# A change to a kernel

A Trainium2 kernel in raw Bass. Each change is traced through the code before it is run; then its result is given, and at the end why.

## The inputs

From the reference program:

~~~python
D_MODEL = 1024
BATCH = 1
SEQ = 256
DEPTH = 1
HEAD_DIM = 64
POOL_WIDTH = D_MODEL // 4
POOL_WINDOWS = (2, 4, 8, 16)
POOL_GROUPS = len(POOL_WINDOWS)
POOL_GROUP_DIM = POOL_WIDTH // POOL_GROUPS
ATTN_WIDTH = D_MODEL - POOL_WIDTH
ATTN_HEADS = ATTN_WIDTH // HEAD_DIM
DILATION_CFG = ((128, 1), (512, 4), (2048, 16))
N_DIL = len(DILATION_CFG)
HEADS_PER_DIL = ATTN_HEADS // N_DIL
ATTN_OUT_WIDTH = HEADS_PER_DIL * HEAD_DIM
IN_PROJ_WIDTH = POOL_WIDTH + 3 * ATTN_WIDTH
OUT_PROJ_WIDTH = POOL_WIDTH + ATTN_OUT_WIDTH
ROT_DIM = HEAD_DIM // 4
ROPE_THETA = 500000.0
D_FF = 11 * D_MODEL // 4
CONV_WIDTH = 3
BLOCK = 128
NORM_EPS = 1e-6
N_MOD = 6
DEPTH_2 = 2
ROPE_THETA_2 = 10000.0
Q_BLOCK = 128
A_HEADS = 8
A_HEAD_DIM = 64
IDX_HEADS = 8
IDX_DIM = 64
DSA_TOPK_MAX = 256
B_HEADS = 8
B_HEAD_DIM = 64
MOBA_BLOCK = 256
MOBA_TOPK = 3
MOBA_Q_CHUNK = 16
EVEN_IN_COLS = int(sum(EVEN_COLS))
EVEN_SPLITS = tuple(int(c) for c in np.cumsum(EVEN_COLS)[:-1])
C_HEADS = 16
def setup_inputs(seed=0):
    out = dict(first_inputs(seed))
    for name, value in second_inputs(seed + 1).items():
        if name != "x":
            out[name + "_2"] = value
    return out
def setup_inputs(seed=0):
    import zlib
    import numpy as np
    out = dict(_drawn_inputs(seed))
    spreads = {}
    factors = {'b_pool': 3.189,
     'conv_b': 4.742,
     'attn_norm_2': 3.709,
     'ffn_norm_2': 8.0,
     'final_norm_2': 2.838,
     'mla_q_norm_2': 8.0,
     'mla_kv_norm_2': 8.0,
     'peer_w_q_2': 3.669,
     'peer_sub_keys_2': 3.68,
     'peer_u_2': 4.106,
     'peer_v_2': 3.675}
    for name, (base, spread) in spreads.items():
        noise = np.random.default_rng([zlib.crc32(name.encode()), seed]).standard_normal(out[name].shape)
        drawn = base * np.exp(spread * noise) if base else spread * noise
        out[name] = __import__('jax').numpy.asarray(drawn.astype(out[name].dtype))
    for name, factor in factors.items():
        out[name] = (out[name] * factor).astype(out[name].dtype)
    return out
~~~

## The kernel

This version passes the check below. Parts that the changes do not touch are left out, as marked.

~~~python
import numpy as np
import concourse.bass as bass
from concourse import mybir
from contextlib import ExitStack
F32 = mybir.dt.float32
U32 = mybir.dt.uint32
I32 = mybir.dt.int32
ALU = mybir.AluOpType
ACT = mybir.ActivationFunctionType
AX = mybir.AxisListType
D = 1024
NEG = -1.0e30
# ... lines 13 to 15 left out
NG = 16
NW = 6
# ... lines 18 to 20 left out
PROJ = {
    "win": (D, [(512 * i, 512) for i in range(5)]),
    "dn": (D_FF, [(0, 512)]),
    "hyi": (D, [(0, 512), (512, 128), (640, 512), (1152, 72), (1224, 512), (1736, 512), (2248, 512)]),
    "hyo": (D, [(0, 512), (512, 512)]),
    "mli": (D, [(0, 512), (512, 512), (1024, 32)]),
    "muq": (768, [(512 * i, 512) for i in range(3)]),
    "mkv": (256, [(512 * i, 512) for i in range(4)]),
# ... lines 29 to 34 stand in the diff
ROUNDS = [(l, tile, hd) for l in range(2) for tile in range(2) for hd in range(8)]
def order():
    steps = []
    def put(*step):
        steps.append(step)
    def ada():
        for i in range(12):
            put("ada", i, 0)
            yield
            put("ada", i, 1)
            if i not in (0, 4, 8, 10):
                put("total", i - 1)
# ... lines 47 to 55 left out
    def projection(name, tiles):
        K, cols = PROJ[name[0]]
        for c in range(len(cols)):
            for k0 in range(0, K // 128, 4):
                for t in tiles:
                    put("mm", name, tiles, c, k0, t)
                    yield 0.85 * min(4, K // 128 - k0)
            for t in tiles:
                put("evac", name, c, t)
    def attention(name, units, cost):
        for u in range(units + 2):
            if u < units:
                put("score", name, u)
            if 1 <= u <= units:
                put("turn", name, u - 1)
            if u >= 2:
                put("value", name, u - 2)
            yield cost
    put("start")
    put("columns")
    mods = ada()
    for _ in range(8):
        next(mods)
# ... lines 79 to 108 stand in the diff
        if 1 <= ch <= 5:
            next(mods)
        if ch == 5:
            put("gfold")
    put("warm")
    for _ in projection(("dn",), (0, 1)):
        pass
    put("down")
    put("dout", 0)
    put("sq", "g0")
    put("norm", "g0")
# ... lines 120 to 214 left out
    for _ in range(3):
# ... lines 216 to 219 left out
    for _ in hy:
# ... lines 221 to 236 left out
class Lane:
    def __init__(self, eng):
        self.e, self.met = eng, {}
    def wait_ge(self, sem, n):
        if self.met.get(id(sem), 0) < n:
            self.met[id(sem)] = n
            self.e.wait_ge(sem, n)
def program(nc, a, out):
    ctx = ExitStack()
    with ctx:
        def sb(name, cols, dt=F32):
            return ctx.enter_context(nc.sbuf_tensor(name, [128, cols], dt))
        def sem(name):
            return ctx.enter_context(nc.semaphore(name))
# ... lines 251 to 253 left out
        hs = sb("hs", 2 * D)
        hTs = sb("hTs", 8 * 256)
        gains = sb("gains", 3 * D)
        tabs = sb("tabs", 4 * 112)
        small = sb("small", 512)
        wring = sb("wring", NW * 2048)
        gring = sb("gring", NG * D)
        keep = sb("keep", 6144)
        work = sb("work", 7232)
        diags = sb("diags", 4 * 128)
        sel_idx = sb("sel_idx", 2 * 128, U32)
        sel_g = sb("sel_g", 2 * 128)
        acts = sb("acts", 2 * 128)
# ... lines 267 to 273 stand in the diff
        stored = sem("stored")
        w_read = sem("w_read")
        vec, ada_read, ms_done, h_ready, x_ready, roped, top_ready, angle, gains_free, ones_ready = (
            sem(n) for n in ("vec", "ada_read", "ms_done", "h_ready", "x_ready", "roped", "top_ready", "angle",
                             "gains_free", "ones_ready"))
        gate_in, chosen, dotted, weighted, y_added, row_added = (
            sem(n) for n in ("gate_in", "chosen", "dotted", "weighted", "y_added", "row_added"))
        sq_done, rt_done, exp_done, silu_exp, sin_done, ffn_act, gate_exp, act_done, diag_ready = (
            sem(n) for n in ("sq_done", "rt_done", "exp_done", "silu_exp", "sin_done", "ffn_act", "gate_exp",
                             "act_done", "diag_ready"))
        summed = sem("summed")
# ... lines 285 to 290 left out
        x = [xs[:, D * t:D * (t + 1)] for t in range(2)]
        h = [hs[:, D * t:D * (t + 1)] for t in range(2)]
        hT = hTs[:, :].rearrange("p (k s) -> p k s", k=8)
        late = [gains[:, D * i:D * (i + 1)] for i in range(3)]
        norm_cols = small[:, 368:392]
        cc = tabs[:, 0:224].rearrange("p (t c) -> p t c", t=2)
# ... lines 297 to 302 stand in the diff
        crow = keep[0:8, 128:256]
        cwT = keep[:, 256:344]
        cwT_and_norms = keep[:, 256:368]
        ones = keep[:, 384:512]
        cT8 = small[:, 0:8]
        cact = small[:, 12:20]
        mod = gring[:, 0:6 * D]
        sh_m, sc_m, gt_m, sh_f, sc_f, gt_f = (mod[:, D * i:D * (i + 1)] for i in range(6))
        poolB = gring[:, 6 * D:8 * D].rearrange("p (s g t) -> p s g t", s=2, g=4)
        bp = gring[:, 8 * D:8 * D + 512]
# ... lines 313 to 323 stand in the diff
        kT6 = keep[:, 0:1536].rearrange("p (b s) -> p b s", b=6)
        vals = keep[:, 1536:2688].rearrange("p (t c) -> p t c", t=2)
        hqT = hTs[:, 0:1536].rearrange("p (b s) -> p b s", b=12)
        eps = small[:, 23:24]
        iw = [small[:, 24 + 0:24 + 8], small[:, 480:488]]
        lin = work[:, 6144:7200]
        krt = work[:, 7200:7232]
        qf = work[:, 3072:4608]
        kf = work[:, 4608:6144].rearrange("p (h w) -> p h w", w=96)
        mkT = keep[:, 0:4096].rearrange("p (b s) -> p b s", b=16)
        mv = keep[:, 4096:6144].rearrange("p (t c) -> p t c", t=2)
# ... lines 335 to 361 left out
        round_n = {r: n for n, r in enumerate(ROUNDS, 1)}
        last_of = [("v", l, t, 7, 15) for l, t in ((0, 0), (0, 1), (1, 0), (1, 1))]
        y_n = {(s[1], s[2]): n for n, s in enumerate(last_of, 1)}
        roped_n = {}
        for s in steps:
            if s[0] == "evac" and (s[1][0], s[2]) == ("win", 3) or s[0] == "mrope" or (
                    s[0] == "evac" and s[1][0] == "hyi" and s[2] < 6):
                roped_n[s] = len(roped_n) + 1
        loads = []
# ... lines 371 to 391 stand in the diff
            m = 2 if name == "x" else 1
            n = 0 if name == "x" else norm_n[name]
            at = 32 + 16 * (n % 8)
            return [small[:, at + m * i:at + m * (i + 1)] for i in range(8)]
# ... lines 396 to 398 left out
        def unit(name, u):
            if name[0] == "a1":
                t, hh = u // 4, u % 4
                segs = []
                for g in range(3):
                    hd = 4 * g + hh
                    r = 64 * (hd % 2)
                    segs.append((qkT[r:r + 64, hd // 2, 128 * t:128 * t + 128], qkT[r:r + 64, 6 + hd // 2, :],
                                 lambda kt, hd=hd: proj[:, kt, 1792 + 64 * hd:1856 + 64 * hd], mask(g, t)))
# ... lines 408 to 434 left out
        def tensor_engine(eng):
# ... lines 436 to 438 left out
            def take(key, who=None):
                b = taken[0] % NB
                taken[0] += 1
                if filled[b]:
                    pe.wait_ge(emptied[b], filled[b])
                filled[b] += 1
                if who is None:
                    taken[1] += 1
                    who = "act" if taken[1] % taken[2] else "vec"
                use[key] = (b, filled[b], who)
                return b, PS[:, 512 * b:512 * b + 512]
            def ready(key):
                b, n, _ = use[key]
                pe.wait_ge(emptied[b], n)
            def turn(key, srcs, who=None):
                for i0 in range(0, len(srcs), 4):
                    b, ps = take((*key, i0), who)
                    grp = srcs[i0:i0 + 4]
                    c = grp[0].shape[1]
                    for i, s in enumerate(grp):
                        ins = pe.e.transpose(ps[0:c, 128 * i:128 * i + 128], s, ident)
                    ins.then_inc(full[b], 1)
            def start():
                pe.wait_ge(l_first, 32)
                b, ps = take("c", "vec")
                pe.e.transpose(ps[:, 0:8], crow, ident[0:8, 0:8]).then_inc(full[b], 1)
            def columns():
                pe.wait_ge(l_cols, 80)
                b, ps = take("cols", "vec")
                pe.e.transpose(ps[:, 0:112], cw[0:112, :], ident[0:112, 0:112]).then_inc(full[b], 1)
            def total(i):
                b, ps = take(("total", i), "vec")
                pe.wait_ge(ada_read, 2 * i + 2)
                pe.e.matmul(ps, ones, accs[i % 2], start=True, stop=True).then_inc(full[b], 1)
            def hturn(name, *_):
# ... lines 474 to 495 left out
            def mm(name, tiles, c, k0, t):
                K, cols = PROJ[name[0]]
                kt, n = K // 128, cols[c][1]
# ... lines 499 to 503 left out
                b, n_full, _ = use[("mm", name, c, t)]
                ps = PS[:, 512 * b:512 * b + n]
                key = ("mm", name, c, k0)
                s, landed = w_at[key]
                pe.wait_ge(w_landed[s], landed)
                lhs_ready(name, t)
                lhs = lhs_of(name, t)
                for k in range(k0, k0 + nk):
                    ins = pe.e.matmul(ps, lhs(k), slot[s][:, k - k0, 0:n], start=(k == 0), stop=(k == kt - 1))
                if k0 + nk == kt:
                    ins.then_inc(full[b], 1)
                    w_free[key] = (full[b], n_full)
                elif t == tiles[-1]:
                    ins.then_inc(w_read, 1)
# ... lines 518 to 524 stand in the diff
                for g in range(4):
                    b, ps = take(("pm", g))
                    for si in range(2):
# ... lines 528 to 536 stand in the diff
                    b, ps = take(("py", t), "vec")
                    for g in range(4):
# ... lines 539 to 549 stand in the diff
                    for i0 in (0, 4, 8, 12):
                        ready(("mq", t, i0))
# ... lines 552 to 557 stand in the diff
                    pe.e.matmul(ps[:, 0:nk], q, k[:, 0:nk], start=True, stop=True).then_inc(full[b], 1)
            def attturn(name, u):
                buf = unit_bufs(name, u)[0]
                pe.wait_ge(exp_done, unit_n[(name, u)])
                turn(("pt", name, u), [buf[:, 128 * i:128 * i + 128] for i in range(unit_blocks(name, u))])
            def value(name, u):
                t, segs, _, _ = unit(name, u)
                nb = unit_blocks(name, u)
                pt = unit_bufs(name, u)[2].rearrange("p (b q) -> p b q", q=128)
                for i0 in range(0, nb, 4):
                    ready(("pt", name, u, i0))
                if name[0] == "hy" and u == 0:
                    ready(("mm", ("hyi", t), 6, t))
                b, ps = take(("value", name, u), "vec")
                for i in range(nb):
# ... lines 573 to 606 stand in the diff
                for key, off in ((("ug", ch), 0), (("uv", ch), 256)):
                    b, n_full, _ = use[key]
                    for j in range(2):
                        for k in range(8):
                            s, landed = w_at[("up", ch, k // 4)]
                            pe.wait_ge(w_landed[s], landed)
# ... lines 613 to 619 stand in the diff
            def hqk(t):
                taken[2] = 4
                pe.wait_ge(roped, roped_n[("evac", ("hyi", t), 5, t)])
                turn(("hq", t), [pj[:, 128 * i:128 * i + 128] for i in range(12)])
                turn(("hk", t), [pj[:, 1536 + 128 * i:1664 + 128 * i] for i in range(6)])
            def index(t):
                nk = 128 * (t + 1)
                for i0 in (0, 4, 8):
                    ready(("hq", t, i0))
                for i0 in (0, 4):
                    ready(("hk", t, i0))
                for g in range(8):
                    r = 64 * (g % 2)
                    b, ps = take(("index", t, g), "act")
                    pe.e.matmul(ps[:, 0:nk], hqT[r:r + 64, 4 + g // 2, :], kT6[r:r + 64, 1, 0:nk], start=True,
                                stop=True).then_inc(full[b], 1)
# ... lines 636 to 643 left out
            def mqk(t):
                pe.wait_ge(roped, roped_n[("mrope", t)])
                turn(("mq", t), [qf[:, 96 * i:96 * i + 96] for i in range(16)])
                turn(("mk", t), [kf[:, i, :] for i in range(16)])
            def keys(t, l):
                s, landed = w_at[("keys", t, l)]
                pe.wait_ge(w_landed[s], landed)
# ... lines 651 to 653 left out
            def qturn(t, l, g):
# ... lines 655 to 659 left out
                for j in range(4):
                    ins = pe.e.matmul(ps[:, 128 * j:128 * j + 128], cqT[:, 4 * g + j, :], kyT[:, 4 * g + j, :],
                                      start=True, stop=True)
                ins.then_inc(full[b], 1)
            def expert(l, t, hd, j):
# ... lines 665 to 669 left out
                    pe.wait_ge(y_added, y_n[(l, t)] - 1)
                pe.wait_ge(diag_ready, n)
                pe.wait_ge(row_landed[i % NG], 16 * (i // NG + 1))
                d = diags[:, 128 * (n % 4):128 * (n % 4) + 128]
# ... lines 674 to 680 stand in the diff
                if s[0] in does:
                    does[s[0]](*s[1:])
        def emptying(lane, me, copy):
            def arrived(key):
                b, n, _ = use[key]
                lane.wait_ge(full[b], n)
                return PS[:, 512 * b:512 * b + 512]
            def freed(key, ins):
                ins.then_inc(emptied[use[key][0]], 1)
                return emptied[use[key][0]], use[key][1]
            def there(key):
                b, n, _ = use[key]
                lane.wait_ge(emptied[b], n)
            def turned(key, n, dst, before=None):
                for i0 in range(0, n, 4):
                    if use[(*key, i0)][2] == me:
                        if before:
                            before()
                        m = min(4, n - i0)
                        d = dst(i0, m)
                        ps = arrived((*key, i0))
                        freed((*key, i0), copy(d, ps[0:d.shape[0], 0:128 * m].rearrange("p (b q) -> p b q", q=128)))
            def hturn(name, *_):
# ... lines 704 to 708 left out
            def evac(name, c, t):
                key = ("mm", name, c, t)
                if use[key][2] != me or name[0] in ("hyo", "mlo") or name[0] == "hyi" and c < 6:
                    return
                c0, n = PROJ[name[0]][1][c]
                ps = arrived(key)[:, 0:n]
                if name[0] == "mkv":
                    v = ps.rearrange("p (h w) -> p h w", w=128)
                    copy(kf[:, 4 * c:4 * c + 4, 0:64], v[:, :, 0:64])
                    freed(key, copy(mv[:, t, 256 * c:256 * c + 256].rearrange("p (h w) -> p h w", w=64),
                                    v[:, :, 64:128]))
                    return
                dst = {"win": lambda: proj[:, t, c0:c0 + n], "dn": lambda: ybuf[:, t, 0:512],
# ... lines 722 to 733 stand in the diff
                def before():
# ... lines 735 to 747 stand in the diff
            def hqk(t):
                turned(("hq", t), 12, lambda i0, n: hqT[:, i0:i0 + n, :])
                turned(("hk", t), 6, lambda i0, n: kT6[:, i0:i0 + n, 128 * t:128 * t + 128])
            def obT(name, t):
                turned(("obT", name, t), 8, lambda i0, n: hT[:, i0:i0 + n, 0:128])
# ... lines 753 to 764 stand in the diff
            if name[2:] == "q":
                return t, lin[:, 0:768], 768, None, lin[:, 0:768], h[t][:, 0:768]
            if name[2:] == "kv":
                return t, lin[:, 768:1024], 256, None, lin[:, 768:1024], h[t][:, 768:1024]
            return t, x[t], D, {"c": lambda: late[int(name[2])], "f": lambda: late[2]}.get(
                name[0], lambda: None)(), h[t], h[t]
        def scalar_engine(eng):
            ac = Lane(eng)
            def copy(dst, src):
                return ac.e.activation(dst, src, ACT.Copy)
            arrived, freed, there, turned, does = emptying(ac, "act", copy)
# ... lines 776 to 808 left out
            def norm(name):
                t, src, n, _, _, junk = norm_of(name)
                c = norm_small(name)
                rows_ready(name)
                ac.e.activation(junk, src, ACT.Square, accum_out=c[0]).then_inc(sq_done, 1)
# ... lines 814 to 820 left out
            def warm():
                ac.wait_ge(ones_ready, 1)
                ac.e.activation(small[:, 22:23], small[:, 20:21], ACT.Sqrt)
            def score(name, u):
                t, segs, scale, _ = unit(name, u)
# ... lines 826 to 829 left out
            def up(ch, half):
                if half:
                    there(("ug", ch))
                    ac.e.activation(conv[ch % 4], conv[ch % 4], ACT.Gelu_apprx_tanh).then_inc(ffn_act, 1)
# ... lines 834 to 853 left out
            def gate(l, t, hd):
                c0 = 128 * t + 16 * hd
                ac.wait_ge(dotted, 16 * round_n[(l, t, hd)])
                ac.e.activation(acts[:, c0:c0 + 16], acts[:, c0:c0 + 16], ACT.Gelu).then_inc(act_done, 1)
# ... lines 858 to 880 left out
        index_read = sem("index_read")
        def vector_engine(eng):
# ... lines 883 to 885 left out
            def done(ins):
                count[0] += 1
                ins.then_inc(vec, 1)
                return vec, count[0]
            def so_far():
                if count[0]:
                    ve.wait_ge(vec, count[0])
            arrived, freed, there, turned, does = emptying(ve, "vec", lambda d, s: e.tensor_copy(d, s))
# ... lines 894 to 905 left out
            def columns():
# ... lines 907 to 920 left out
            def ada(i, g):
                ac = accs[i % 2]
                s, landed = w_at[("ada", i, g)]
                ve.wait_ge(w_landed[s], landed)
# ... lines 925 to 928 left out
                for k in range(4 * g, 4 * g + 4):
                    if k == 0:
                        ins = e.tensor_scalar(ac, slot[s][:, 0, :], cact[:, 0:1], None, ALU.mult)
                    else:
                        ins = e.scalar_tensor_tensor(ac, slot[s][:, k % 4, :], cact[:, k:k + 1], ac, ALU.mult, ALU.add)
                    if k % 4 == 3:
                        ins.then_inc(ada_read, 1)
                        ve.wait_ge(ada_read, 2 * i + g + 1)
                    else:
                        ve.wait_ge(*done(ins))
# ... lines 939 to 943 left out
                freed(("total", i), e.tensor_tensor(mc, ps, mc, ALU.add))
# ... lines 945 to 950 left out
            def xnorm():
                c = norm_small("x")
                ve.wait_ge(sq_done, 2)
                e.tensor_scalar(c[1], c[0], 1.0 / D, EPS, ALU.mult, ALU.add).then_inc(ms_done, 1)
# ... lines 955 to 973 left out
            def norm(name):
                t, src, n, g, dst, _ = norm_of(name)
# ... lines 976 to 980 left out
                if g is not None:
                    ve.wait_ge(l_gains2, 48)
                    e.scalar_tensor_tensor(dst, src, c[7], g, ALU.mult, ALU.mult).then_inc(h_ready, 1)
                elif dst is not None:
                    e.tensor_scalar(dst, src, c[7], None, ALU.mult).then_inc(h_ready, 1)
# ... lines 986 to 992 stand in the diff
                ve.wait_ge(l_tabs, 32)
                ve.wait_ge(*done(e.tensor_copy(small[:, 8:12], ipos[:, 0:4])))
                for t in range(2):
# ... lines 996 to 1003 left out
                ang, n1, r1, r2 = (angb[:, i, :, :] for i in range(4))
                for n, (shift, back) in enumerate(((0.0, 0.0), (0.25, float(np.float32(np.pi / 2)))), 1):
# ... lines 1006 to 1009 left out
                    ve.wait_ge(*done(e.scalar_tensor_tensor(r1, n1, -C1, ang, ALU.mult, ALU.add)))
                    ve.wait_ge(*done(e.scalar_tensor_tensor(r2, n1, -C2, r1, ALU.mult, ALU.add)))
                    ve.wait_ge(*done(e.scalar_tensor_tensor(r1, n1, -C3, r2, ALU.mult, ALU.add)))
                    ve.wait_ge(*done(e.tensor_scalar(r2, r1, back, PI, ALU.add, ALU.min)))
                    e.tensor_scalar(r1, r2, -PI, None, ALU.max).then_inc(angle, 1)
                    ve.wait_ge(sin_done, n)
                ve.wait_ge(*done(e.tensor_tensor(ss, ss, sgn.unsqueeze(1).to_broadcast([128, 2, 112]), ALU.mult)))
            def rope(dst, src, t, which, heads, b1, b2):
                o, w = which
                hw = w // 2
                c = cc[:, t, o:o + w].unsqueeze(1).to_broadcast([128, heads, w])
                s0 = ss[:, t, o:o + hw].unsqueeze(1).to_broadcast([128, heads, hw])
                s1 = ss[:, t, o + hw:o + w].unsqueeze(1).to_broadcast([128, heads, hw])
                va = b1[:, 0:heads * w].rearrange("p (h w) -> p h w", w=w)
                vb = b2[:, 0:heads * w].rearrange("p (h w) -> p h w", w=w)
                done(e.tensor_tensor(va, src, c, ALU.mult))
                done(e.tensor_tensor(vb[:, :, 0:hw], src[:, :, hw:w], s0, ALU.mult))
                return (e.tensor_tensor(vb[:, :, hw:w], src[:, :, 0:hw], s1, ALU.mult),
                        lambda: e.tensor_tensor(dst, va, vb, ALU.add))
            TR16, TR64, TR32 = (0, 16), (16, 64), (80, 32)
            def evac(name, c, t):
                key = ("mm", name, c, t)
                if name[0] == "win" and c == 3:
# ... lines 1033 to 1040 stand in the diff
                elif name[0] in ("hyo", "mlo"):
                    ps = arrived(key)
                    xt = x[t][:, 512 * c:512 * c + 512]
                    freed(key, e.tensor_tensor(xt, ps, xt, ALU.add))
                elif name[0] == "hyi" and c < 6:
                    c0 = PROJ["hyi"][1][c][0]
                    at, w = SPOTS[c0]
                    ps = arrived(key)
                    i = 2 * c
                    r1, r2 = (work[:, 512 * (n % 6):512 * (n % 6) + 512] for n in (i, i + 1))
                    dst = pj[:, at:at + w]
                    last, total = rope(dst.rearrange("p (h w) -> p h w", w=64),
                                       ps[:, 0:w].rearrange("p (h w) -> p h w", w=64), t, TR64, w // 64, r1, r2)
                    if c0 == 512:
                        done(last)
                        read = freed(key, e.tensor_copy(vals[:, t, 0:64], ps[:, 64:128]))
                    elif c0 == 1152:
                        done(last)
                        read = freed(key, e.tensor_copy(iw[t], ps[:, 64:72]))
                    else:
                        read = freed(key, last)
                    so_far()
                    ve.wait_ge(*read)
                    if w == 64:
                        ve.wait_ge(*done(total()))
# ... lines 1066 to 1072 stand in the diff
                    ve.wait_ge(*freed(("py", t), e.tensor_tensor(cat[:, t, 0:256], ps[:, 0:256], bp[:, 0:256], ALU.add)))
                    done(e.tensor_tensor(cat[:, t, 0:256], cat[:, t, 0:256], bp[:, 256:512], ALU.mult))
            def score(name, u):
                t, segs, scale, _ = unit(name, u)
# ... lines 1077 to 1079 left out
                if name[0] == "hy" and u < 8:
                    sc = work[:, 3072:3072 + nk]
# ... lines 1082 to 1094 left out
                for g, (_, _, _, m) in enumerate(segs):
                    ps = arrived(("score", name, u, g))
                    last = freed(("score", name, u, g), e.tensor_tensor_reduce(
                        buf[:, nk * g:nk * g + nk], ps[:, 0:nk], m[:, 0:nk], 1.0, LOW, ALU.add, ALU.max, s[:, g:g + 1]))
                    ve.wait_ge(*last)
# ... lines 1100 to 1104 left out
            def attturn(name, u):
# ... lines 1106 to 1108 left out
            def value(name, u):
                t, _, _, dst = unit(name, u)
# ... lines 1111 to 1114 left out
            def fold():
# ... lines 1116 to 1121 left out
            def up(ch, half):
# ... lines 1123 to 1126 left out
                for j in range(2):
# ... lines 1128 to 1134 left out
                    ins = e.scalar_tensor_tensor(acc[:, 2:256], gp[:, 0:254], cwT[:, jj:jj + 1], acc[:, 2:256],
# ... lines 1136 to 1141 left out
                ve.wait_ge(ffn_act, ch + 1)
                freed(("uv", ch), e.tensor_tensor(gT[:, 2 * ch:2 * ch + 2, :],
                                                  acc_.rearrange("p (j s) -> p j s", j=2),
                                                  ps.rearrange("p (j s) -> p j s", j=2), ALU.mult))
# ... lines 1146 to 1151 left out
            def index(t):
                nk = 128 * (t + 1)
                sc = work[:, 3072:3072 + nk]
                for g in range(8):
                    q = work[:, 3584 + 256 * (g % 2):3584 + 256 * (g % 2) + nk]
                    there(("index", t, g))
                    if g == 0:
                        ins = e.tensor_scalar(sc, q, iw[t][:, 0:1], None, ALU.mult)
                    else:
                        ins = e.scalar_tensor_tensor(sc, q, iw[t][:, g:g + 1], sc, ALU.mult, ALU.add)
                    ins.then_inc(index_read, 1)
# ... lines 1163 to 1165 left out
            def mrope_key(t):
# ... lines 1167 to 1169 left out
                last, total = rope(krt.unsqueeze(1), kr, t, TR32, 1, h[t][:, 0:32], h[t][:, 32:64])
# ... lines 1171 to 1173 left out
            def mrope(t):
# ... lines 1175 to 1179 left out
                last, total = rope(qv, qv, t, TR32, 16, h[t][:, 0:512], h[t][:, 512:1024])
# ... lines 1181 to 1183 left out
                e.tensor_copy(kf[:, :, 64:96], krt.unsqueeze(1).to_broadcast([128, 16, 32])).then_inc(roped, 1)
# ... lines 1185 to 1279 left out
            def gate(l, t, hd):
                c0 = 128 * t + 16 * hd
# ... lines 1282 to 1285 left out
            def expert(l, t, hd, j):
# ... lines 1287 to 1295 left out
                if (hd, j) == (7, 15):
# ... lines 1297 to 1299 left out
                    for n in range(2):
                        xn = x[t][:, 512 * n:512 * n + 512]
                        ins = e.tensor_tensor(xn, ybank[n], xn, ALU.add)
                    ins.then_inc(y_added, 1)
            own = {"start": start, "ada": ada, "finish": finish, "xnorm": xnorm, "xscale": xscale, "norm": norm, "add": add,
                   "angles": angles, "score": score, "value": value, "fold": fold, "up": up, "gfold": gfold,
# ... lines 1306 to 1312 stand in the diff
                        part[s[0]](*s[1:])
        def sync_engine(eng):
# ... lines 1315 to 1321 stand in the diff
                    sp.e.dma_start(slot[s][:, 0:nk, col:col + n], src).then_inc(w_landed[s], 16)
            def group(landed, *pairs):
                for dst, src in pairs:
                    sp.e.dma_start(dst, src).then_inc(landed, 16)
# ... lines 1326 to 1332 left out
            def ada(i, g):
# ... lines 1334 to 1338 left out
                if (i, g) == (4, 1):
                    group(l_bias1, (mod[:, 2048:4096], a["b_ada"][0, 2048:4096].partition_broadcast(128)))
                if (i, g) == (8, 1):
                    group(l_gains, (mod[:, 4096:6144], a["b_ada"][0, 4096:6144].partition_broadcast(128)),
# ... lines 1343 to 1345 left out
                group(l_tabs, (consts[:, 128:C_END], a["consts"][:, 128:C_END]), (ipos[:, :], a["pos"]))
            def poolload():
                group(l_pool, (gring[:, 6 * D:8 * D], a["pool_band"]),
                      (bp[:, 0:256], a["b_pool"][0].rearrange("g c -> (g c)").partition_broadcast(128)),
# ... lines 1350 to 1367 stand in the diff
            def gains2():
                sp.wait_ge(gains_free, 1)
                group(l_gains2, *((late[l], a["ffn_norm_2"][l].partition_broadcast(128)) for l in range(2)),
                      (late[2], a["final_norm_2"].partition_broadcast(128)))
            def down():
                for k0 in range(0, 22, 4):
                    weights(("down", k0), [(0, a["w_down"][0], 128 * k0, min(4, 22 - k0), 512, 512)])
            def keys(t, l):
                s, _ = w_at[("keys", t, l)]
                sp.wait_ge(*w_free[w_before[("keys", t, l)]])
                kv = wring[:, 2048 * s:2048 * s + 2048].rearrange("p (b c) -> p b c", b=16)
                sp.e.dma_start(kv, a["peer_sub_keys_2"][l].rearrange("h t n c -> n (h t) c")).then_inc(w_landed[s], 16)
            def norm(name):
# ... lines 1381 to 1385 left out
            def warm():
# ... lines 1387 to 1389 left out
            does = {"start": start, "ada": ada, "xscale": xscale, "poolload": poolload, "mm": mm, "wout": wout, "up": up,
# ... lines 1391 to 1469 left out
~~~

## The check

Each version is built for the chip and then run in the instruction-level simulator with its race detector on. The run must end, and the outputs must be finite and agree with the reference within bounds. A version can fail by a data race, a semaphore race, a deadlock, NaN or inf, wrong values, a read of memory that it has not written, or a refusal by the build. The simulator fills memory that was never written with NaN and refuses most reads of bytes that still belong to an earlier tile.

## Change 1, to the kernel above

~~~diff
--- before.py
+++ after.py
@@ -29,6 +29,7 @@
     "mlo": (D, [(0, 512), (512, 512)]),
     "wq": (D, [(512 * i, 512) for i in range(4)]),
 }
+HELD = {("mm", ("win",), 4, 0): 9, ("mm", ("win",), 4, 4): 14}
 SPOTS = {0: (0, 512), 512: (1536, 64), 640: (512, 512), 1152: (1664, 64), 1224: (1024, 512), 1736: (1792, 512)}
 def by_vector(l, t, hd, j):
     return j % 4 == 3 if (l, t) == (1, 1) else hd < 4 and j % 2 == 1
@@ -79,30 +80,70 @@
     put("xnorm")
     put("xscale")
     put("mod", "x0")
-    win = projection(("win",), (0, 1))
-    next(win)
+    def win(c, *tiles):
+        for k0 in (0, 4):
+            for t in tiles:
+                put("mm", ("win",), tiles, c, k0, t)
+                if k0 and t == tiles[-1]:
+                    for tile in tiles:
+                        put("evac", ("win",), c, tile)
+                yield
+    def win_first():
+        yield from win(0, 0, 1)
+        yield from win(1, 0, 1)
+        put("pm")
+        yield from win(2, 0, 1)
+        put("py")
+        yield from win(3, 0)
+        yield from win(4, 0)
+    def win_later():
+        yield from win(3, 1)
+        yield from win(4, 1)
+    early = win_first()
+    next(early)
     put("mod", "x1")
     put("angles")
-    for n, _ in enumerate(win, 1):
-        if n % 2 == 1 and n < 16:
+    for n, _ in enumerate(early, 1):
+        if n % 2 == 1:
             next(mods)
-        if n == 14:
+        if n == 4:
             put("poolload")
-    put("pool")
+    put("qkturn", 0)
+    later = win_later()
+    next(later)
     for n, _ in enumerate(attention(("a1",), 8, 1.0)):
-        if n % 2 and n < 10:
+        if n < 4:
+            for _ in later:
+                break
+        if n < 5:
             next(mods)
-    put("warm")
-    put("fold")
-    put("cat")
-    put("wout")
-    for step in (("out", 0), ("sq", "y0"), ("norm", "y0"), ("add", "y0"), ("out", 1), ("sq", "f0"), ("norm", "f0"),
-                 ("sq", "y1"), ("norm", "y1"), ("add", "y1")):
-        put(*step)
+        if n == 1:
+            put("qkturn", 1)
+        if n == 5:
+            put("fold")
+            put("cat", 0)
+        if n == 6:
+            put("wout", 0)
+            put("out", 0)
+        if n == 7:
+            put("warm")
+            put("sq", "y0")
+            put("norm", "y0")
+            put("add", "y0")
+        if n == 8:
+            put("sq", "f0")
+            put("norm", "f0")
     put("mod", "f0")
+    put("cat", 1)
+    put("wout", 1)
+    put("out", 1)
+    put("sq", "y1")
+    put("norm", "y1")
+    put("add", "y1")
     put("up", 0, 0)
     put("sq", "f1")
     put("norm", "f1")
+    put("up", 1, 0)
     put("mod", "f1")
     for ch in range(11):
         put("up", ch, 1)
@@ -267,7 +308,7 @@
         ipos = sb("ipos", 4, I32)
         full = [sem(f"full{i}") for i in range(NB)]
         emptied = [sem(f"emptied{i}") for i in range(NB)]
-        w_landed = [sem(f"w_landed{i}") for i in range(NW)]
+        w_landed = [sem(f"w_landed{i}") for i in range(NW + len(HELD))]
         row_landed = [sem(f"row_landed{i}") for i in range(NG)]
         l_first, l_cols, l_x, l_bias0, l_bias1, l_gains, l_tabs, l_pool, l_gains2 = (
             sem(n) for n in ("l_first", "l_cols", "l_x", "l_bias0", "l_bias1", "l_gains", "l_tabs", "l_pool", "l_gains2"))
@@ -297,6 +338,7 @@
         ss = tabs[:, 224:448].rearrange("p (t c) -> p t c", t=2)
         ybank = [PS[:, 512 * i:512 * (i + 1)] for i in (6, 7)]
         slot = [wring[:, 2048 * i:2048 * (i + 1)].rearrange("p (k n) -> p k n", n=512) for i in range(NW)]
+        slot += [gring[:, D * i:D * i + 2048].rearrange("p (k n) -> p k n", n=512) for i in HELD.values()]
         row = [gring[:, D * i:D * (i + 1)] for i in range(NG)]
         gain = late + [gring[:, 13 * D:14 * D]]
         cw = keep[:, 0:128]
@@ -313,11 +355,12 @@
         wp = gring[0:64, 8 * D + 512:8 * D + 768].rearrange("p (g c) -> p g c", g=4)
         accs = [gring[:, 12 * D + 512 * i:12 * D + 512 * i + 512] for i in range(2)]
         proj = keep[:, 1024:6144].rearrange("p (t c) -> p t c", t=2)
-        cat = hs[:, 0:1024].rearrange("p (t c) -> p t c", t=2)
+        cat = hs[:, :].rearrange("p (t c) -> p t c", t=2)[:, :, 0:512]
         mixT = hs[0:64, 1024:2048].rearrange("p (g t) -> p g t", g=4)
         qkT = work[:, 3072:6144].rearrange("p (b s) -> p b s", b=12)
         angb = work[:, 0:1120].rearrange("p (b t c) -> p b t c", b=5, t=2)
         ybuf = work[:, 3072:5120].rearrange("p (t c) -> p t c", t=2)
+        yout = [proj[:, t, 256:1280] for t in range(2)]
         gT = keep[:, 512:512 + 22 * 256].rearrange("p (j s) -> p j s", j=22)
         conv = [work[:, 1024 + 512 * i:1024 + 512 * (i + 1)] for i in range(4)]
         pj = work[:, 3072:5632]
@@ -371,21 +414,24 @@
         for s in steps:
             if s[0] == "ada":
                 loads.append((s, 1))
-            elif s[0] == "mm" and s[5] == s[2][0]:
+            elif s[0] == "mm" and s[5] == s[2][0] and (s[1], s[2]) != (("win",), (1,)):
                 loads.append((("mm", s[1], s[3], s[4]), 1))
             elif s[0] == "keys":
                 loads.append((s, 1))
-            elif s[0] == "wout":
+            elif s == ("wout", 0):
                 loads += [(("wout", c, 0), 1) for c in range(2)]
-            elif s[0] == "up" and (s[1], s[2]) != (0, 1):
+            elif s[0] == "up" and (s[1] > 1 or s[2] == 0):
                 loads += [(("up", s[1], g), 2) for g in range(2)]
             elif s[0] == "down":
                 loads += [(("down", k0), 1) for k0 in range(0, 22, 4)]
         w_at, w_before, tally = {}, {}, [0] * NW
-        for n, (key, parts) in enumerate(loads):
+        for n, key in enumerate(HELD):
+            w_at[key] = (NW + n, 16)
+        ringed = [load for load in loads if load[0] not in HELD]
+        for n, (key, parts) in enumerate(ringed):
             tally[n % NW] += 16 * parts
             w_at[key] = (n % NW, tally[n % NW])
-            w_before[key] = loads[n - NW][0] if n >= NW else None
+            w_before[key] = ringed[n - NW][0] if n >= NW else None
         use = {}
         w_free = {s: (ada_read, 2 * s[1] + s[2] + 1) for s, _ in loads if s[0] == "ada"}
         def norm_small(name):
@@ -518,7 +564,7 @@
                     pe.read = pe.read + 1
                     w_free[key] = (w_read, pe.read)
             pe.read = 0
-            def pool():
+            def poolmix():
                 pe.wait_ge(l_pool, 64)
                 for t in range(2):
                     ready(("mm", ("win",), 0, t))
@@ -528,9 +574,7 @@
                         ins = pe.e.matmul(ps[0:64, 0:256], proj[:, si, 64 * g:64 * g + 64], poolB[:, si, g, :],
                                           start=(si == 0), stop=(si == 1))
                     ins.then_inc(full[b], 1)
-                for t in range(2):
-                    pe.wait_ge(roped, roped_n[("evac", ("win",), 3, t)])
-                    turn(("qk", t), [proj[:, t, 256 + 128 * i:384 + 128 * i] for i in range(12)])
+            def pooled():
                 for g in range(4):
                     ready(("pm", g))
                 for t in range(2):
@@ -539,11 +583,9 @@
                         ins = pe.e.matmul(ps[:, 64 * g:64 * g + 64], mixT[:, g, 128 * t:128 * t + 128], wp[:, g, :],
                                           start=True, stop=True)
                     ins.then_inc(full[b], 1)
-                for t in range(2):
-                    for i0 in (0, 4, 8):
-                        ready(("qk", t, i0))
-                    for c in (3, 4):
-                        ready(("mm", ("win",), c, t))
+            def qkturn(t):
+                pe.wait_ge(roped, roped_n[("evac", ("win",), 3, t)])
+                turn(("qk", t), [proj[:, t, 256 + 128 * i:384 + 128 * i] for i in range(12)])
             def score(name, u):
                 t, segs, _, _ = unit(name, u)
                 if u == 0 and name[0] == "ml":
@@ -552,6 +594,11 @@
                         ready(("mk", t, i0))
                     for c in range(4):
                         ready(("mm", ("mkv", t), c, t))
+                if name[0] == "a1" and u in (0, 4):
+                    for i0 in (0, 4, 8):
+                        ready(("qk", t, i0))
+                    for c in (3, 4):
+                        ready(("mm", ("win",), c, t))
                 nk = 128 * (t + 1)
                 for g, (q, k, _, _) in enumerate(segs):
                     b, ps = take(("score", name, u, g), "vec")
@@ -573,34 +620,36 @@
                     ins = pe.e.matmul(ps[:, 0:64], pt[:, i, :], segs[i // (t + 1)][2](i % (t + 1)), start=(i == 0),
                                       stop=(i == nb - 1))
                 ins.then_inc(full[b], 1)
-            def catturn():
-                for u in range(8):
+            def catturn(t):
+                for u in range(4 * t, 4 * t + 4):
                     ready(("value", ("a1",), u))
+                turn(("catT", t), [cat[:, t, 128 * i:128 * i + 128] for i in range(4)])
+            def wout(t):
+                ready(("catT", t, 0))
+                for c in range(2):
+                    b, ps = take(("wo", t, c))
+                    s, landed = w_at[("wout", c, 0)]
+                    pe.wait_ge(w_landed[s], landed)
+                    for k in range(4):
+                        ins = pe.e.matmul(ps, hT[:, k, 128 * t:128 * t + 128], slot[s][:, k, :], start=(k == 0),
+                                          stop=(k == 3))
+                    ins.then_inc(full[b], 1)
+                    w_free[("wout", c, 0)] = (full[b], use[("wo", t, c)][1])
+            def down():
                 for t in range(2):
-                    turn(("catT", t), [cat[:, t, 128 * i:128 * i + 128] for i in range(4)])
-            def apart(key, lhs, kt, groups, banks):
-                for t in range(2):
-                    for c in groups:
-                        b, ps = take((*key, t, c))
-                        for k in range(kt):
-                            load = ("wout", c, 0) if key[0] == "wo" else ("down", k - k % 4)
-                            s, landed = w_at[load]
-                            pe.wait_ge(w_landed[s], landed)
-                            ins = pe.e.matmul(ps, lhs(k, t), slot[s][:, k % 4, :], start=(k == 0), stop=(k == kt - 1))
-                            w_free[load] = (full[b], use[(*key, t, c)][1])
-                        ins.then_inc(full[b], 1)
-            def wout():
-                for t in range(2):
-                    ready(("catT", t, 0))
-                apart(("wo",), lambda k, t: hT[:, k, 128 * t:128 * t + 128], 4, (0, 1), None)
-            def down():
-                apart(("dn2",), lambda k, t: gT[:, k, 128 * t:128 * t + 128], 22, (0,), None)
+                    b, ps = take(("dn2", t, 0))
+                    for k in range(22):
+                        s, landed = w_at[("down", k - k % 4)]
+                        pe.wait_ge(w_landed[s], landed)
+                        ins = pe.e.matmul(ps, gT[:, k, 128 * t:128 * t + 128], slot[s][:, k % 4, :], start=(k == 0),
+                                          stop=(k == 21))
+                        w_free[("down", k - k % 4)] = (full[b], use[("dn2", t, 0)][1])
+                    ins.then_inc(full[b], 1)
             def up(ch, half):
-                if half or ch == 0:
-                    if half == 0 or ch:
-                        take(("ug", ch), "vec")
-                        take(("uv", ch), "vec")
-                c0, n = ((0, 128) if half == 0 else (128, 128)) if ch == 0 else (0, 256)
+                if half == 0 or ch > 1:
+                    take(("ug", ch), "vec")
+                    take(("uv", ch), "vec")
+                c0, n = (128 * half, 128) if ch < 2 else (0, 256)
                 if ch == 0:
                     for _, i0 in h_groups(f"f{half}"):
                         ready(("hT", f"f{half}", i0))
@@ -613,7 +662,7 @@
                             ins = pe.e.matmul(PS[:, 512 * b + 256 * j + c0:512 * b + 256 * j + c0 + n],
                                               slot[s][:, k % 4, off + 128 * j:off + 128 * j + 128], hT[:, k, c0:c0 + n],
                                               start=(k == 0), stop=(k == 7))
-                    if half or ch:
+                    if half:
                         ins.then_inc(full[b], 1)
                         for g in range(2):
                             w_free[("up", ch, g)] = (full[b], n_full)
@@ -674,7 +723,8 @@
                 first, last = (l, t, hd, j) in first_sum, (l, t, hd, j) in last_sum
                 pe.e.matmul(ybank[0], d, row[i % NG][:, 0:512], start=first, stop=last)
                 pe.e.matmul(ybank[1], d, row[i % NG][:, 512:1024], start=first, stop=last).then_inc(summed, 1)
-            does = {"start": start, "columns": columns, "total": total, "mod": hturn, "hT": hturn, "mm": mm, "pool": pool, "score": score,
+            does = {"start": start, "columns": columns, "total": total, "mod": hturn, "hT": hturn, "mm": mm, "pm": poolmix, "py": pooled, "qkturn": qkturn,
+                    "score": score,
                     "turn": attturn, "value": value, "cat": catturn, "wout": wout, "up": up, "down": down, "hqk": hqk,
                     "index": index, "obT": obT, "lin": linturn, "mqk": mqk, "keys": keys, "qturn": qturn, "v": expert}
             for s in steps:
@@ -722,12 +772,12 @@
                        "hyi": lambda: vals[:, t, 64:576], "mli": lambda: lin[:, c0:c0 + n],
                        "muq": lambda: qf[:, c0:c0 + n]}[name[0]]()
                 freed(key, copy(dst, ps))
-            def pool():
+            def poolmix():
                 for g in range(4):
                     if use[("pm", g)][2] == me:
                         freed(("pm", g), copy(mixT[:, g, :], arrived(("pm", g))[0:64, 0:256]))
-                for t in range(2):
-                    turned(("qk", t), 12, lambda i0, n: qkT[:, i0:i0 + n, 128 * t:128 * t + 128])
+            def qkturn(t):
+                turned(("qk", t), 12, lambda i0, n: qkT[:, i0:i0 + n, 128 * t:128 * t + 128])
             def attturn(name, u):
                 pt, back = unit_bufs(name, u)[2:]
                 ptv = pt.rearrange("p (b q) -> p b q", q=128)
@@ -735,13 +785,12 @@
                     if u >= back:
                         arrived(("value", name, u - back))
                 turned(("pt", name, u), unit_blocks(name, u), lambda i0, n: ptv[:, i0:i0 + n, :], before)
-            def catturn():
-                for t in range(2):
-                    turned(("catT", t), 4, lambda i0, n: hT[:, i0:i0 + n, 128 * t:128 * t + 128])
+            def catturn(t):
+                turned(("catT", t), 4, lambda i0, n: hT[:, i0:i0 + n, 128 * t:128 * t + 128])
             def wo_out(t):
                 for c in range(2):
                     if use[("wo", t, c)][2] == me:
-                        freed(("wo", t, c), copy(ybuf[:, t, 512 * c:512 * c + 512], arrived(("wo", t, c))))
+                        freed(("wo", t, c), copy(yout[t][:, 512 * c:512 * c + 512], arrived(("wo", t, c))))
             def dn_out(t):
                 if use[("dn2", t, 0)][2] == me:
                     freed(("dn2", t, 0), copy(ybuf[:, t, 512:1024], arrived(("dn2", t, 0))))
@@ -753,12 +802,14 @@
             def mqk(t):
                 turned(("mq", t), 16, lambda i0, n: mqT[:, i0:i0 + n, :])
                 turned(("mk", t), 16, lambda i0, n: mkT[0:96, i0:i0 + n, 128 * t:128 * t + 128])
-            does = {"mod": hturn, "hTe": hturn, "evac": evac, "pool": pool, "turn": attturn, "cat": catturn,
+            does = {"mod": hturn, "hTe": hturn, "evac": evac, "pm": poolmix, "qkturn": qkturn, "turn": attturn, "cat": catturn,
                     "out": wo_out, "dout": dn_out, "hqk": hqk, "obT": obT, "mqk": mqk}
             return arrived, freed, there, turned, does
         def norm_of(name):
             t = int(name[3] if name[:3] == "fin" else name[1])
-            if name[0] in "yg":
+            if name[0] == "y":
+                return t, yout[t], D, None, None, h[t]
+            if name[0] == "g":
                 return t, ybuf[:, t, :], D, None, None, h[t]
             if name[0] == "f" and name[:3] != "fin":
                 return t, x[t], D, None, None, h[t]
@@ -986,7 +1037,7 @@
             def add(name):
                 t = int(name[1])
                 gt = gt_m if name[0] == "y" else gt_f
-                y = ybuf[:, t, :]
+                y = yout[t] if name[0] == "y" else ybuf[:, t, :]
                 ve.wait_ge(*done(e.scalar_tensor_tensor(y, y, norm_small(name)[7], gt, ALU.mult, ALU.mult)))
                 e.tensor_tensor(x[t], x[t], y, ALU.add).then_inc(x_ready, 1)
             def angles():
@@ -1033,8 +1084,8 @@
                     for i in range(4):
                         there(("mm", name, i, t))
                     src = proj[:, t, 256:1792].rearrange("p (h w) -> p h w", w=64)[:, :, 0:16]
-                    o = 1024 * t
-                    last, total = rope(src, src, t, TR16, 24, work[:, o:o + 384], work[:, o + 512:o + 896])
+                    r1, r2 = (keep[:, 512:896], hs[:, 1536:1920]) if t else (work[:, 0:384], work[:, 512:896])
+                    last, total = rope(src, src, t, TR16, 24, r1, r2)
                     done(last)
                     so_far()
                     total().then_inc(roped, 1)
@@ -1066,7 +1117,7 @@
                         e.tensor_copy(pj[:, at + 64:at + 128], dst).then_inc(roped, 1)
                     else:
                         total().then_inc(roped, 1)
-            def pool():
+            def pooled():
                 for t in range(2):
                     ps = arrived(("py", t))
                     ve.wait_ge(l_pool, 64)
@@ -1306,7 +1357,7 @@
                    "index": index, "mrope": mrope, "u": dot, "gate": gate, "v": expert, "pick": pick}
             first = {"mod": modulate, "turn": attturn, "lin": mrope_key}
             own.update({"columns": columns, "hTe": hturn_gain, "lin": linturn})
-            after = {"evac": evac, "pool": pool}
+            after = {"evac": evac, "py": pooled}
             for s in steps:
                 for part in (first, does, own, after):
                     if s[0] in part:
@@ -1315,7 +1366,7 @@
             sp = Lane(eng)
             def weights(key, parts):
                 s, _ = w_at[key]
-                if w_before[key]:
+                if w_before.get(key):
                     sp.wait_ge(*w_free[w_before[key]])
                 for col, w, r0, nk, c0, n in parts:
                     src = w[r0:r0 + 128 * nk, c0:c0 + n].rearrange("(k p) n -> p k n", p=128)
@@ -1350,18 +1401,20 @@
                       (bp[:, 256:512], a["pool_scale"][0].partition_broadcast(128)),
                       (wp, a["w_pool"][0].rearrange("g c d -> c g d")))
             def mm(name, tiles, c, k0, t):
-                if t != tiles[0]:
+                if t != tiles[0] or (name, tiles) == (("win",), (1,)):
                     return
                 K, cols = PROJ[name[0]]
                 w = {"win": "w_in", "dn": "w_down", "hyi": "hyb_w_in_2", "hyo": "hyb_w_out_2", "mli": "mla_w_in_2",
                      "muq": "mla_w_uq_2", "mkv": "mla_w_ukv_2", "mlo": "mla_w_out_2", "wq": "peer_w_q_2"}[name[0]]
                 l = name[2] if name[0] == "wq" else 0
                 weights(("mm", name, c, k0), [(0, a[w][l], 128 * k0, min(4, K // 128 - k0), *cols[c])])
-            def wout():
+            def wout(t):
+                if t:
+                    return
                 for c in range(2):
                     weights(("wout", c, 0), [(0, a["w_out"][0], 0, 4, 512 * c, 512)])
             def up(ch, half):
-                if (ch, half) != (0, 1):
+                if half == 0 or ch > 1:
                     for g in range(2):
                         weights(("up", ch, g), [(0, a["w_up"][0], 512 * g, 4, 256 * ch, 256),
                                                 (256, a["w_up"][0], 512 * g, 4, D_FF + 256 * ch, 256)])
~~~

### Trace

1. Hunks in order.
- `HELD` maps win column 4's two loads to gring rows 9 and 14.
- The schedule has a new `win` generator, `win_first`/`win_later`, attention interleaved with tile 1's projection, and `cat`/`wout`/`out` split by tile.
- `up(1, 0)` now comes early.
- `w_landed` and `slot` grow by 2.
- `cat` becomes strided in hs, and `yout` lies in proj.
- The load list filters out HELD keys and tile-1 win loads.
- PE: `pool` is split into `poolmix`, `pooled` and `qkturn`; `score` waits for qk at u 0 and 4; `catturn`, `wout`, `down` and `up` are reworked.
- The emptying side is split the same way. `norm_of` and `add` use `yout`. The rope scratch of tile 1 moves.
- Sync: `w_before.get`, and the `mm`, `wout` and `up` guards.

2. `win` and the mods count. The `yield` stands inside `for t in tiles`, so `win_first` yields 4+4+4+2+2 = 16 times. The first `next` emits mm c0 k0=0 for tile 0 only. `put("mod", "x1")` follows, then tile 1's mm, so PE does not wait on its own later transposes. The remaining n runs 1..15, and the odd values give 8 calls of `next(mods)`. Attention with `n < 5` gives 5, so 8+8+5 = 21 come before `mod f0`. The old code also had 8+8+5. The ada work is complete to the same point.

3. Is `pm` ahead of `poolload`? At n=4 the body puts `poolload`, right after mm c1 k0 tile 0. `pm` is put when c2 starts, at n=8. Sync issues the load earlier, and PE has `pe.wait_ge(l_pool, 64)`, which four groups of 16 satisfy. Closed.

4. HELD slots. Rows 9–10 and 14–15 of gring lie outside mod (0–5), poolB (6–7), bp/wp (row 8 up to +768), accs (row 12) and the gain in row 13. The loads signal `w_landed[6]` and `w_landed[7]`, each reaching 16, and `w_at[key] = (NW + n, 16)` agrees. `w_before.get(key)` is None for them, so sync does not wait. The later gathers into those rows are in lines left out.

5. The c3 loads are used twice. `w_free` for c3 is overwritten when tile 1's mm is built, so the recorded release is the last read. The guard on sync and the filter in `loads` both drop tiles `(1,)`, so the counts agree.

6. Buffers. cat tile 1 is hs 1024:1536, over mixT. `pooled` on the vector engine writes it after `arrived(("py", 1))`, signalled by the last py matmul. The Trainium skill's TensorE page has matmuls complete in program order, so both tiles' reads of mixT are over by then. Rope tile 1's hs 1536:1920 comes later in the vector order than that. `yout` covers proj columns 256:1280; the values start at 1792. `out` waits for wo, which PE issues after both `qkturn`s.

7. PSUM banks held across other work. `take` does `b = taken[0] % NB`, then `if filled[b]: pe.wait_ge(emptied[b], filled[b])`. A projection's bank opens at k0=0 and closes at k0=4: `start=(k == 0)`, `stop=(k == kt - 1)`, with `then_inc(full[b], 1)` only when `k0 + nk == kt`. The `take` itself is in lines 499 to 503, left out, but both halves use `use[("mm", name, c, t)]`, so one bank is held in between. How many takes may fall inside? PS has 8 banks (the PSUM page: 8 of 2 KiB), so NB is at most 8.

8. Early part: c0 k0 opens two banks, and only an ada total or two lands before k0=4. The span is small, so it closes.

9. `win_later`, first trip. `next(later)` puts mm c3 k0=0 tile 1, opening one bank. Attention n=0 puts score 0, which is 3 takes (a1 has three segs, `for g in range(3)`). The body then resumes `later`: mm c3 k0=4 and evac. Three takes lie inside, so this is safe. `for _ in later: break` leaves the generator alive, since the name still holds it.

10. Middle trip. n=1 puts score 1 and turn 0; the body resumes `later`, which puts mm c4 k0=0 tile 1. Call its take T. The same body then runs `next(mods)`, perhaps with a total, and `put("qkturn", 1)`. The turn has 12 sources in groups of four: T+1, T+2, T+3.

11. Still with c4 open, attention goes to u=2 before it yields:
- score 2, three segs: T+4, T+5, T+6;
- turn 1: `value` indexes blocks as `segs[i // (t + 1)]`, so tile 0 has 3 blocks, one group: T+7;
- value 0: one take, T+8.

Only after that yield does the n=2 body resume `later` and put mm c4 k0=4. Counted without any total, value 0 is the eighth take after T. With NB = 8 it lands on the very bank of T; a smaller NB or a total makes an earlier take land there.

12. Can that wait be met? `filled[b]` already counts T, so PE waits for `emptied[b]` to reach T's number. That increment comes from `freed` in the evac of c4 tile 1, which first waits for `full[b]`. The increment of `full[b]` is on the k0=4 matmul, behind the waiting instruction in PE's own stream. PE therefore waits on itself. Neither the vector nor the scalar engine has another increment of `emptied[b]` for that use. No timing changes the count, since the takes are numbered when the program is built.

13. Is anything before this point a fault? qkturn 1 waits for `roped_n` of evac win 3 tile 1, which was put at n=0 and needs only finished projections. `score` at u=0 waits for qk tile 0 and win c3, c4 of tile 0, all put earlier. Both close.

14. Remaining places. `up(1, 0)` holds four banks (ug0, uv0, ug1, uv1) while the `mod f1` transposes of eight blocks take two more: six, within eight. The accumulation groups in a bank finish one after another, so a later `start` costs nothing. The handlers of the vector side for half 0 are in lines left out.

15. Weighing: the bank cycle of steps 10 to 12 is met on every schedule and is reached in attention, long before the outputs. No race was found ahead of it. The forecast is a hang: the tensor engine waits for a bank held by its own unfinished c4 projection of tile 1.

Verdict before the run: it deadlocks (chance of passing: 4 in 100).

### Result

The version deadlocked.

~~~text
DeadlockException: Deadlock detected!
simulate(): machine quiescent with 19 timeline(s) still parked — deadlock:
  Core 0: DVE waits for PE, PE waits for ACT, ACT waits for DVE.
  Core 0: DVE is stuck at I-4557 (CustomDveAnt, kernel.py:1148): full3 (Sem103
~~~

## Why change 1 failed

Another version passed the same check. Against the failing version:

~~~diff
--- before.py
+++ after.py
@@ -112,9 +112,8 @@
     later = win_later()
     next(later)
     for n, _ in enumerate(attention(("a1",), 8, 1.0)):
-        if n < 4:
-            for _ in later:
-                break
+        for _ in zip(range((1, 2)[n] if n < 2 else 0), later):
+            pass
         if n < 5:
             next(mods)
         if n == 1:
~~~

The tensor engine waits for a PSUM bank that only its own later instruction can release. `for _ in later: break` advances tile 1's projection one `yield` per attention step. At n=1 it emits column 4's k0=0 matmuls, which take a bank; k0=4, the half with `ins.then_inc(full[b], 1)`, comes only at n=2.

Between them stand `qkturn` 1 (three takes) and score 2 (three takes). `take` then does `pe.wait_ge(emptied[b], filled[b])`. NB is not printed; `ybank` keeps banks 6 and 7, so six ring banks are likely. Without an ada total, the sixth take, score 2's third segment, then returns to the held bank.

The message fits. The vector engine is parked on full3, by line offset in `score`'s `tensor_tensor_reduce`. The scalar engine likely waits for that score. The tensor engine waits for the evac of column 4, which itself needs the k0=4 matmul queued behind the wait.

The repair, `zip(range((1, 2)[n] if n < 2 else 0), later)`, emits both halves and the evac together at n=1, before `next(mods)` and `qkturn`. It removes the cycle rather than hiding it. The rule comes from the code: these semaphores and in-order streams would hang a chip too (not run).

The trace in hindsight. The forecast was right, with the right cause. Steps 9 to 12 decided it: column 4's bank is held from n=1 to n=2.

Step 8 is false: "only an ada total or two lands before k0=4". `put("mod", "x1")` comes after tile 0's c0 k0=0 matmul, so its transposes also take banks there (their count is in left-out lines). The passing version has the same order, so it fits.

Step 11's "With NB = 8" example is only conditional, but the message puts the block in `score`, by the count score 2 and so earlier than value 0, which agrees with its clause on a smaller NB or a total. Step 14's "within eight" uses only step 7's upper bound: with six ring banks its six would fill the ring exactly, and the passing version keeps that code. NB, `unit_blocks` and the ada totals rested on left-out lines.

To carry over. When an accumulation that keeps a PSUM ring bank is interleaved with other work, count every bank taken between its first and last matmul; if that reaches the ring size, the tensor engine waits on itself.
